# A change to a kernel

A Trainium2 kernel in Tile. Each change is traced through the code before it is run; then its result is given, and at the end why.

## The inputs

From the reference program:

~~~python
D_MODEL = 1024
BATCH = 1
SEQ = 256
DEPTH = 2
CTX_LEN = 256
GRID_W = 64
MLA_HEADS = 8
MLA_NOPE = 64
MLA_ROPE = 32
MLA_V = 64
MLA_QK = MLA_NOPE + MLA_ROPE
Q_LORA = 768
KV_LORA = 256
NA_HEADS = 8
NA_DIM = 64
NA_KH = 8
NA_KW = 16
D_FF = 4 * D_MODEL
N_BRANCH = 2
ROPE_BASE = 10000.0
ROPE_PAIRS = MLA_ROPE // 4
EPS = 1e-6
Q_BLOCK = 128
OFF_CQ = N_BRANCH * D_MODEL
OFF_CKV = OFF_CQ + Q_LORA
OFF_KR = OFF_CKV + KV_LORA
OFF_NA = OFF_KR + MLA_ROPE
IN_COLS = OFF_NA + 3 * NA_HEADS * NA_DIM
kernel_name = "hybrid_mla_natten_dit_trunk"
_drawn_inputs = setup_inputs
def setup_inputs(seed: int = 0) -> dict:
    key = jax.random.key(seed)
    ks = jax.random.split(key, 24)
    L = DEPTH
    gain = lambda k, n: 1.0 + _normal(k, (L, n), 0.1)
    return {
        "x": _normal(ks[0], (BATCH, SEQ, D_MODEL), 1.0),
        "c": _normal(ks[1], (BATCH, D_MODEL), 1.0),
        "ctx": _normal(ks[2], (BATCH, CTX_LEN, D_MODEL), 1.0),
        "c_ctx": _normal(ks[3], (D_MODEL,), 1.0),
        "w_ada": _normal(ks[4], (L, D_MODEL, 6 * D_MODEL), D_MODEL ** -0.5),
        "b_ada": _normal(ks[5], (L, 6 * D_MODEL), 0.02),
        "g_attn": gain(ks[6], D_MODEL),
        "w_in": _normal(ks[7], (L, D_MODEL, IN_COLS), D_MODEL ** -0.5),
        "g_qa": gain(ks[8], Q_LORA),
        "w_uq": _normal(ks[9], (L, Q_LORA, MLA_HEADS * MLA_QK), Q_LORA ** -0.5),
        "g_kva": gain(ks[10], KV_LORA),
        "w_ukv": _normal(ks[11], (L, KV_LORA, MLA_HEADS * (MLA_NOPE + MLA_V)), KV_LORA ** -0.5),
        "g_mla_q": gain(ks[12], MLA_QK),
        "g_mla_k": gain(ks[13], MLA_QK),
        "g_na_q": gain(ks[14], NA_DIM),
        "g_na_k": gain(ks[15], NA_DIM),
        "rpb": _normal(ks[16], (L, NA_HEADS, 2 * NA_KH - 1, 2 * NA_KW - 1), 0.1),
        "w_mla_o": _normal(ks[17], (L, MLA_HEADS * MLA_V, D_MODEL), (MLA_HEADS * MLA_V) ** -0.5),
        "w_na_o": _normal(ks[18], (L, NA_HEADS * NA_DIM, D_MODEL), (NA_HEADS * NA_DIM) ** -0.5),
        "w_out": _normal(ks[19], (L, D_MODEL, D_MODEL), D_MODEL ** -0.5),
        "g_mlp": gain(ks[20], D_MODEL),
        "w_ff1": _normal(ks[21], (L, D_MODEL, D_FF), D_MODEL ** -0.5),
        "w_ff2": _normal(ks[22], (L, D_FF, D_MODEL), D_FF ** -0.5),
    }
def setup_inputs(seed=0):
    import zlib
    import numpy as np
    out = dict(_drawn_inputs(seed))
    spreads = {}
    factors = {'g_attn': 3.37,
     'g_qa': 8.0,
     'g_kva': 3.461,
     'g_mla_q': 8.0,
     'g_mla_k': 8.0,
     'g_na_q': 8.0,
     'g_na_k': 8.0,
     'rpb': 8.0}
    for name, (base, spread) in spreads.items():
        noise = np.random.default_rng([zlib.crc32(name.encode()), seed]).standard_normal(out[name].shape)
        drawn = base * np.exp(spread * noise) if base else spread * noise
        out[name] = __import__('jax').numpy.asarray(drawn.astype(out[name].dtype))
    for name, factor in factors.items():
        out[name] = (out[name] * factor).astype(out[name].dtype)
    return out
~~~

## The kernel

This version passes the check below.

~~~python
from contextlib import ExitStack
import concourse.bass as bass
import concourse.tile as tile
from concourse import mybir
from concourse._compat import with_exitstack
F32 = mybir.dt.float32
F32R = mybir.dt.float32r
AF = mybir.ActivationFunctionType
ALU = mybir.AluOpType
AX = mybir.AxisListType.X
D = 1024
KD = 8
DEPTH = 2
LC = 256
LX = 256
TT = LC + LX
GW = 64
ROWS = LX // GW
NH = 8
NOPE = 64
RD = 32
HD = 64
QK = NOPE + RD
QL = 768
KVL = 256
DFF = 4096
OFF_CQ = 2 * D
OFF_CKV = OFF_CQ + QL
OFF_KR = OFF_CKV + KVL
OFF_NA = OFF_KR + RD
RW = 31
RPB = 15 * RW
EPS = 1e-6
NRAW, NHL, NTMP = 5, 3, 5
NG0 = 6
NSP = (3, 3, 3)
QSC = float(QK) ** -0.5
NSC = float(HD) ** -0.5
@with_exitstack
def trunk(ctx: ExitStack, tc, t):
    nc = tc.nc
    PSUM = bass.MemoryType.PSUM
    const = ctx.enter_context(tc.tile_pool(name="const", bufs=1))
    wp = ctx.enter_context(tc.tile_pool(name="w", bufs=1))
    act = ctx.enter_context(tc.tile_pool(name="act", bufs=1))
    sp = ctx.enter_context(tc.tile_pool(name="sp", bufs=1))
    pp = ctx.enter_context(tc.tile_pool(name="pp", bufs=1, space=PSUM))
    BANKS = {"A": 3, "B": 2, "C": 2, "D": 1}
    def ps(tag):
        return pp.tile([128, 512], F32, tag="ps" + tag, name="ps" + tag, bufs=BANKS[tag])
    cyc = [0]
    def psx():
        cyc[0] += 1
        return ps("ABACBAC"[cyc[0] % 7])
    ident = const.tile([128, 128], F32, name="ident")
    nc.sync.dma_start(out=ident, in_=t["ident"])
    rev = const.tile([128, 128], F32, name="rev")
    wmask = const.tile([128, GW], F32, name="wmask")
    ropec = const.tile([128, 2, 2, RD], F32, name="ropec")
    ropeq = const.tile([128, DEPTH, 2, 2, RD], F32, name="ropeq")
    gqr = const.tile([128, DEPTH, RD], F32, name="gqr")
    gkr = const.tile([128, DEPTH, RD], F32, name="gkr")
    gcm = const.tile([QK, DEPTH], F32, name="gcm")
    gcn = const.tile([128, DEPTH], F32, name="gcn")
    def bc(ap2d):
        return bass.AP(tensor=ap2d.tensor, offset=ap2d.offset, ap=[[0, 128]] + list(ap2d.ap))
    ones = const.tile([128, 4], F32, name="ones")
    nc.vector.memset(ones[:, 0:1], 1.0 / D)
    nc.vector.memset(ones[:, 1:2], 1.0 / QL)
    nc.vector.memset(ones[:, 2:3], 1.0 / KVL)
    nc.vector.memset(ones[:, 3:4], 1.0)
    mhalf = const.tile([128, 1], F32, name="mhalf")
    nc.vector.memset(mhalf, -0.5)
    NPR = 48 + 8 + 8 + 6 + 2
    prow = [const.tile([NPR, 128], F32, name=f"prow{l}") for l in range(DEPTH)]
    crow = const.tile([16, 128], F32, name="crow")
    pT = const.tile([128, DEPTH, NPR], F32, name="pT")
    cT = const.tile([128, 16], F32, name="cT")
    xT_d = tc.dram_tile([128, KD, TT], F32, name="xT_d")
    g_d = tc.dram_tile([128, 16, TT], F32, name="g_d")
    def mm3(out, sh, sl, mh, ml, first, last):
        nc.tensor.matmul(out, sh, mh, start=first, stop=False)
        nc.tensor.matmul(out, sh, ml, start=False, stop=False)
        nc.tensor.matmul(out, sl, mh, start=False, stop=last)
    def raw_tile():
        return wp.tile([128, 1024], F32, tag="raw", name="raw", bufs=NRAW)
    def hl_tile():
        hi = wp.tile([128, 1024], F32R, tag="whi", name="whi", bufs=NHL)
        lo = wp.tile([128, 1024], F32R, tag="wlo", name="wlo", bufs=NHL)
        return hi, lo
    def v3(tl, k, n):
        return tl[:, : k * n].rearrange("p (k n) -> p k n", k=k)
    def wraw(w, k0, kc, c0, cols, alt=None):
        raw = v3(alt() if alt else raw_tile(), kc, cols)
        nc.sync.dma_start(
            out=raw,
            in_=w[k0 * 128:(k0 + kc) * 128, c0:c0 + cols].rearrange("(k p) f -> p k f", p=128),
        )
        return raw
    def wsplit(src, k, n):
        hi, lo = hl_tile()
        hi, lo = v3(hi, k, n), v3(lo, k, n)
        nc.scalar.activation(out=hi, in_=src, func=AF.Copy)
        nc.vector.tensor_tensor(out=lo, in0=src, in1=hi.bitcast(F32), op=ALU.subtract)
        return hi, lo
    def proj_a(w, k0, kc, f0, nf, moves, cols, evac, bank=None):
        mh, ml = moves
        N = cols.stop - cols.start
        per = 8 // kc
        for f in range(0, nf, per):
            raw = wraw(w, k0, kc, (f0 + f) * 128, per * 128)
            h, lo = wsplit(raw, kc, per * 128)
            for j in range(per):
                fs = slice(j * 128, (j + 1) * 128)
                o = (ps(bank[(f + j) % len(bank)]) if bank else psx())[:, :N]
                for k in range(kc):
                    mm3(o, h[:, k, fs], lo[:, k, fs], mh(k)[:, cols], ml(k)[:, cols], k == 0, k == kc - 1)
                evac(f + j, o)
                flush()
                if side:
                    next(side[0], None)
    side = []
    def rsqrt(dst, src):
        n = 1
        for d in src.shape[1:]:
            n *= d
        e = mhalf[:, 0:1].to_broadcast([128, n])
        return nc.gpsimd.tensor_tensor(out=dst, in0=src, in1=e, op=ALU.pow)
    silu = const.tile([128, KD, 32], F32, name="silu")
    modT = [const.tile([128, 48, 2], F32, name=f"modT{l}") for l in range(DEPTH)]
    A1 = [const.tile([128, KD, 2], F32, name=f"A1_{l}") for l in range(DEPTH)]
    A2 = [const.tile([128, KD, 2], F32, name=f"A2_{l}") for l in range(DEPTH)]
    G1 = [const.tile([128, KD, 2], F32, name=f"G1_{l}") for l in range(DEPTH)]
    def mod_use(l, j, f, n, m):
        if j in (1, 4):
            go = 48 if j == 1 else 56
            A = (A1 if j == 1 else A2)[l]
            nc.vector.scalar_tensor_tensor(
                out=A[:, f:f + n, :], in0=m, scalar=1.0,
                in1=pT[:, l, go + f:go + f + n].unsqueeze(2).to_broadcast([128, n, 2]),
                op0=ALU.add, op1=ALU.mult)
        if j == 2:
            nc.vector.tensor_scalar(out=G1[l][:, f:f + n, :], in0=m, scalar1=0.5, scalar2=None, op0=ALU.mult)
    def ada_unit(l, j, f, bank="C", alt=None, defer=False):
        c0 = j * 8 + f
        o = ps(bank)
        for r in range(2):
            raw = wraw(t["w_ada"][l], r * 4, 4, c0 * 128, 256, alt)
            for g in range(4):
                k = r * 4 + g
                nc.tensor.matmul(
                    o[32 * g:32 * g + 32, :256], silu[:, k], raw[:, g],
                    start=(r == 0), stop=(r == 1),
                    tile_position=(0, 32 * g),
                )
        s = sp.tile([128, 256], F32, tag="ada", name="ada", bufs=2)
        nc.scalar.activation(out=s, in_=o[:, :256], func=AF.Copy)
        def second():
            o2 = ps(bank)
            for b in range(2):
                nc.tensor.transpose(o2[:, b * 128:(b + 1) * 128], s[:, b * 128:(b + 1) * 128], ident)
            m = modT[l][:, c0:c0 + 2, :]
            nc.vector.tensor_reduce(
                out=m, in_=o2[:, :256].rearrange("p (b g z) -> p b z g", b=2, g=4)[:, :, 0:2, :],
                op=ALU.add, axis=AX,
            )
            nc.vector.tensor_tensor(
                out=m, in0=m, in1=pT[:, l, c0:c0 + 2].unsqueeze(2).to_broadcast([128, 2, 2]), op=ALU.add)
            mod_use(l, j, f, 2, m)
        if not defer:
            return second()
        ada_late.append(second)
    ada_late = []
    def ada_side(l, parts, acc):
        for j in parts:
            a = acc()
            for k in range(KD):
                raw = wraw(t["w_ada"][l], k, 1, j * D, D)[:, 0]
                for z in range(2):
                    sc = silu[:, k, z:z + 1]
                    if k == 0:
                        nc.vector.tensor_scalar(out=a[:, z], in0=raw, scalar1=sc, scalar2=None, op0=ALU.mult)
                    else:
                        nc.vector.scalar_tensor_tensor(out=a[:, z], in0=raw, scalar=sc, in1=a[:, z],
                                                       op0=ALU.mult, op1=ALU.add)
                yield
            o = ps("C")
            for g in range(4):
                nc.tensor.matmul(o[32 * g:32 * g + 32, :], ones[:, 3:4].to_broadcast([128, 32]),
                                 a[:, g // 2, g % 2 * 512:g % 2 * 512 + 512], start=True, stop=True,
                                 tile_position=(0, 32 * g))
            s = sp.tile([128, TT], F32, tag="tmp", name="ada", bufs=NTMP)
            nc.scalar.activation(out=s, in_=o, func=AF.Copy)
            yield
            o = ps("C")
            for b in range(4):
                nc.tensor.transpose(o[:, b * 128:(b + 1) * 128], s[:, b * 128:(b + 1) * 128], ident)
            m = modT[l][:, j * 8:j * 8 + 8, :]
            o = o.rearrange("p (b z h i) -> p z h b i", b=4, z=2, h=2)[:, :, :, :, 0]
            for z in range(2):
                nc.vector.tensor_tensor(out=m[:, :, z].rearrange("p (h b) -> p h b", h=2), in0=o[:, z],
                                        in1=pT[:, l, j * 8:j * 8 + 8].rearrange("p (h b) -> p h b", h=2), op=ALU.add)
            mod_use(l, j, 0, 8, m)
            yield
    def r_tok(acc, T, col):
        nt = T // 128
        o = ps("D")
        for i in range(nt):
            nc.tensor.matmul(o[:, i:i + 1], acc[:, i * 128:(i + 1) * 128], ones[:, col:col + 1],
                             start=True, stop=True)
        ms = sp.tile([128, 4], F32, tag="ms", name="ms", bufs=2)
        nc.vector.tensor_scalar(out=ms[:, :nt], in0=o[:, :nt], scalar1=EPS, scalar2=None, op0=ALU.add)
        r = sp.tile([128, 4], F32, tag="rt", name="rt", bufs=4)
        rsqrt(r[:, :nt], ms[:, :nt])
        return r
    def r_bcast(r, T):
        o = ps("D")
        for i in range(T // 128):
            nc.tensor.matmul(o[:, i * 128:(i + 1) * 128], r[:, i:i + 1].to_broadcast([128, 128]), ident,
                             start=True, stop=True)
        return o
    def sumsq(xT, T):
        acc = sp.tile([128, TT], F32, tag="acc", name="acc", bufs=2)
        for k in range(KD):
            sq = sp.tile([128, TT], F32, tag="tmp", name="sq", bufs=NTMP)
            if k == 0:
                nc.scalar.activation(out=acc[:, :T], in_=xT[:, k, :], func=AF.Square)
            else:
                nc.scalar.activation(out=sq[:, :T], in_=xT[:, k, :], func=AF.Square)
                nc.vector.tensor_tensor(out=acc[:, :T], in0=acc[:, :T], in1=sq[:, :T], op=ALU.add)
        return acc
    def norm_apply(k, xT, R, A, SH, hh, hl, streams):
        T = streams[-1][1].stop
        u = sp.tile([128, TT], F32, tag="tmp", name="u", bufs=NTMP)
        for s, c in streams:
            nc.vector.scalar_tensor_tensor(out=u[:, c], in0=xT[:, k, c], scalar=A[:, k, s:s + 1],
                                           in1=R[:, c], op0=ALU.mult, op1=ALU.mult)
        for s, c in streams:
            nc.scalar.activation(out=hh[:, k, c], in_=u[:, c], func=AF.Identity, bias=SH[:, k, s:s + 1])
        for s, c in streams:
            nc.vector.scalar_tensor_tensor(out=hl[:, k, c], in0=u[:, c], scalar=SH[:, k, s:s + 1],
                                           in1=hh[:, k, c].bitcast(F32), op0=ALU.add, op1=ALU.subtract)
    def atile(tag, T=TT, dt=F32R, n=8):
        a = act.tile([128, 4096], dt, tag=tag, name=tag, bufs=2 if tag in "hG" else 1)
        return a[:, :n * T].rearrange("p (k n) -> p k n", k=n)
    def load_rows(l, eng):
        o = 0
        for src, n in ((t["b_ada"][l], 48), (t["g_attn"][l], 8), (t["g_mlp"][l], 8), (t["g_qa"][l], 6),
                       (t["g_kva"][l], 2)):
            eng.dma_start(out=prow[l][o:o + n, :], in_=src.rearrange("(r q) -> r q", q=128))
            o += n
    def rows_t(l):
        o = ps("D")
        nc.tensor.transpose(o[:, :NPR], prow[l], ident[:NPR, :NPR])
        nc.vector.tensor_copy(pT[:, l, :], o[:, :NPR])
    warm = const.tile([128, 1], F32, name="warm")
    nc.scalar.activation(out=warm, in_=mhalf, func=AF.Exp)
    nc.sync.dma_start(out=crow[0:8, :], in_=t["c"][0].rearrange("(r q) -> r q", q=128))
    nc.sync.dma_start(out=crow[8:16, :], in_=t["c_ctx"].rearrange("(r q) -> r q", q=128))
    pre_ctx = ExitStack()
    xpool = pre_ctx.enter_context(tc.tile_pool(name="pre", bufs=1))
    xT = xpool.tile([128, KD, TT], F32, name="xT")
    gcm2 = xpool.tile([NOPE, DEPTH], F32, name="gcm2")
    gcn2 = xpool.tile([128, DEPTH], F32, name="gcn2")
    xrow = act.tile([128, 4096], F32, tag="G", name="xrow", bufs=2).rearrange("p (i d) -> p i d", i=4)
    for i in range(4):
        src = t["ctx"] if i < 2 else t["x"]
        nc.gpsimd.dma_start(out=xrow[:, i], in_=src[0, (i % 2) * 128:(i % 2 + 1) * 128, :])
    load_rows(0, nc.scalar)
    o = ps("D")
    nc.tensor.transpose(o[:, :16], crow, ident[:16, :16])
    nc.vector.tensor_copy(cT, o[:, :16])
    nc.vector.memset(silu, 0.0)
    e = const.tile([128, 16], F32, name="e")
    nc.scalar.activation(out=e, in_=cT, func=AF.Exp, scale=-1.0)
    nc.vector.tensor_scalar(out=e, in0=e, scalar1=1.0, scalar2=None, op0=ALU.add)
    nc.vector.reciprocal(out=e, in_=e)
    for z in range(2):
        cs = slice(8 - 8 * z, 16 - 8 * z)
        nc.vector.tensor_tensor(out=silu[:, :, z], in0=cT[:, cs], in1=e[:, cs], op=ALU.mult)
    rows_t(0)
    def late_consts():
        dma = nc.gpsimd.dma_start
        dma(out=gqr, in_=bc(t["g_mla_q"][:, NOPE:QK]))
        dma(out=gkr, in_=bc(t["g_mla_k"][:, NOPE:QK]))
        dma(out=ropec, in_=t["rope"])
        dma(out=gcm[0:NOPE, :], in_=t["g_mla_q"][:, 0:NOPE].rearrange("l d -> d l"))
        dma(out=gcm2, in_=t["g_mla_k"][:, 0:NOPE].rearrange("l d -> d l"))
        for z in (0, HD):
            dma(out=gcn[z:z + HD, :], in_=t["g_na_q"].rearrange("l d -> d l"))
            dma(out=gcn2[z:z + HD, :], in_=t["g_na_k"].rearrange("l d -> d l"))
        dma(out=rev, in_=t["rev"])
        dma(out=wmask, in_=t["wmask"])
        load_rows(1, nc.gpsimd)
        keep, v = tc.keep_in_program_order, nc.vector
        keep(v.memset(gcm[NOPE:QK, :], 1.0))
        keep(v.tensor_scalar(out=gqr, in0=gqr, scalar1=QSC, scalar2=None, op0=ALU.mult))
        keep(v.scalar_tensor_tensor(out=gcm[0:NOPE], in0=gcm[0:NOPE], scalar=QSC, in1=gcm2, op0=ALU.mult, op1=ALU.mult))
        keep(v.scalar_tensor_tensor(out=gcn, in0=gcn, scalar=NSC, in1=gcn2, op0=ALU.mult, op1=ALU.mult))
        for l in range(DEPTH):
            keep(v.tensor_tensor(out=ropeq[:, l].rearrange("p a b d -> p (a b) d"),
                                 in0=ropec.rearrange("p a b d -> p (a b) d"),
                                 in1=gqr[:, l, :].unsqueeze(1).to_broadcast([128, 4, RD]), op=ALU.mult))
    ss0 = const.tile([128, 4], F32, name="ss0")
    for i in range(4):
        junk = xpool.tile([128, D], F32, tag="junk", name="junk", bufs=1)
        nc.scalar.activation(out=junk, in_=xrow[:, i], func=AF.Square, accum_out=ss0[:, i:i + 1])
    nc.vector.tensor_scalar(out=ss0, in0=ss0, scalar1=1.0 / D, scalar2=EPS, op0=ALU.mult, op1=ALU.add)
    r0 = sp.tile([128, 4], F32, tag="rt", name="rt", bufs=4)
    r0_ins = rsqrt(r0, ss0)
    R0p = r_bcast(r0, TT)
    R0 = sp.tile([128, TT], F32, tag="acc", name="R0", bufs=2)
    nc.scalar.activation(out=R0, in_=R0p, func=AF.Copy)
    def load_xT(k):
        o = ps("CD"[k % 2])
        for i in range(4):
            nc.tensor.transpose(o[:, i * 128:(i + 1) * 128], xrow[:, i, k * 128:(k + 1) * 128], ident)
        if k % 2:
            nc.vector.tensor_copy(xT[:, k, :], o)
        else:
            nc.scalar.activation(out=xT[:, k, :], in_=o, func=AF.Copy)
    spare = act.tile([128, 6144], F32, tag="M", name="spare", bufs=1).rearrange("p (i n) -> p i n", i=6)
    nalt = [0]
    def alt():
        nalt[0] += 1
        return spare[:, nalt[0] % 6]
    both = [(0, slice(0, LC)), (1, slice(LC, TT))]
    fill = []
    def filler(n, bank="C"):
        flush()
        for _ in range(min(n, len(fill))):
            ada_unit(*fill.pop(0), bank, None, True)
    def rms_x(xT, T, n):
        n = min(n, len(fill))
        left = list(range(6))
        if n:
            sp_ = act.tile([128, 6144], F32, tag="M", name="spare", bufs=1).rearrange("p (i n) -> p i n", i=6)
        def unit():
            if len(left) > 6 - 2 * n:
                ada_unit(*fill.pop(0), "C", lambda: sp_[:, left.pop(0)])
        acc = sumsq(xT, T)
        unit()
        r = r_tok(acc, T, 0)
        unit()
        R = r_bcast(r, T)
        unit()
        return R
    def flush():
        while ada_late:
            ada_late.pop(0)()
    for l in range(DEPTH):
        last = l == DEPTH - 1
        c_lat = slice(LC, TT)
        c_all = slice(0, TT)
        c_q = c_lat if last else c_all
        TQ = c_q.stop - c_q.start
        q0 = c_q.start // 128
        nq = TQ // 128
        w_in = t["w_in"][l]
        SH1, SH2, GT2 = modT[l][:, 0:8, :], modT[l][:, 24:32, :], modT[l][:, 40:48, :]
        if l == 0:
            R = R0
        else:
            R = rms_x(xT, TT, NSP[2])
        hh, hl = atile("h"), atile("h")
        cqp = [ps("A"), ps("A"), ps("A"), ps("B"), ps("B"), ps("C") if l else ps("C")]
        for kk in range(0, KD, 2):
            def ada2(k):
                if l == 0 and k < KD:
                    ada_unit(0, 1, k, "C", alt)
                    ada_unit(0, 0, k, "D", alt)
            if kk == 0:
                ada2(0)
            raws = [wraw(w_in, k, 1, OFF_CQ, QL) for k in (kk, kk + 1)]
            if l == 0 and kk == 0:
                for k in range(KD):
                    load_xT(k)
            ada2(kk + 2)
            for k, raw in zip((kk, kk + 1), raws):
                norm_apply(k, xT, R, A1[l], SH1, hh, hl, both)
                wh, wl = wsplit(raw, 1, QL)
                for f in range(6):
                    fs = slice(f * 128, (f + 1) * 128)
                    mm3(cqp[f][:, :TQ], wh[:, 0, fs], wl[:, 0, fs], hh[:, k, c_q], hl[:, k, c_q],
                        k == 0, k == KD - 1)
        if l == 0:
            fill += [(0, j, f) for j in (2, 4, 3, 5) for f in range(0, 8, 2)]
            fill += [(1, j, f) for j in (3, 5) for f in range(0, 8, 2)]
        if l == 0:
            with tc.issue_after(r0_ins.ins):
                late_consts()
        nc.sync.dma_start(out=xT_d, in_=xT)
        pre_ctx.close()
        ap_ctx = ExitStack()
        ap = ap_ctx.enter_context(tc.tile_pool(name=f"attn{l}", bufs=1))
        ch, cl = atile("G"), atile("G")
        def lat_evac(f, g, src, cols, acc, first):
            n = cols.stop - cols.start
            sq = acc if first else sp.tile([128, TT], F32, tag="tmp", name="sq", bufs=NTMP)
            nc.scalar.activation(out=sq[:, :n], in_=src, func=AF.Square)
            if not first:
                nc.vector.tensor_tensor(out=acc[:, :n], in0=acc[:, :n], in1=sq[:, :n], op=ALU.add)
            nc.scalar.activation(out=ch[:, f, cols], in_=src, func=AF.Copy, scale=g)
            nc.vector.scalar_tensor_tensor(out=cl[:, f, cols], in0=src, scalar=g,
                                           in1=ch[:, f, cols].bitcast(F32), op0=ALU.mult, op1=ALU.subtract)
        acck = sp.tile([128, TT], F32, tag="acc", name="acck", bufs=2)
        def ckv_evac(f, o):
            lat_evac(6 + f, pT[:, l, 70 + f:71 + f], o, c_all, acck, f == 0)
        mqk = act.tile([128, 6144], F32, tag="M", name="mqk", bufs=1)
        mqk = mqk.rearrange("p (t h d) -> p t h d", t=8, h=NH)
        mq, mk = mqk[:, 0:4], mqk[:, 4:8]
        mv = ap.tile([128, 4, NH, HD], F32, tag="v", name="mv", bufs=1)
        kr = ap.tile([128, 4, RD], F32, tag="kr", name="kr", bufs=1)
        krs = ap.tile([128, 4], F32, tag="krs", name="krs", bufs=1)
        def proj_b(load, nk, act_h, act_l, toks, N, evac):
            tiles = [load(i) for i in range(nk)]
            total = sum(len(x[2]) for x in tiles)
            for p0 in range(0, len(toks), 2):
                pair = toks[p0:p0 + 2]
                outs = [ps("A")[:, :N] for _ in pair]
                n = 0
                for wh, wl, ks in tiles:
                    for j, k in enumerate(ks):
                        for o, tk in zip(outs, pair):
                            cs = slice(tk * 128, (tk + 1) * 128)
                            mm3(o, act_h(k)[:, cs], act_l(k)[:, cs], wh[:, j], wl[:, j], n == 0, n == total - 1)
                        n += 1
                for o, tk in zip(outs, pair):
                    evac(tk, o)
        H = lambda k: hh[:, k]
        Lo = lambda k: hl[:, k]
        def loader(w, k0, c0, W, kper, kc):
            def f(i):
                raw = wraw(w, k0 + i * kper, kper, c0, W)
                h, lo = wsplit(raw, kper, W)
                return h, lo, list(range(i * kper, (i + 1) * kper))
            return f
        def small(tag, n=8, bufs=4):
            return sp.tile([128, n], F32, tag=tag, name=tag, bufs=bufs)
        def sqt():
            return sp.tile([128, TT], F32, tag="tmp", name="sq", bufs=NTMP)
        def head_ss(dst, src, n, dim, scale=1.0):
            sq = sqt()[:, :n * dim].rearrange("p (h d) -> p h d", h=n)
            nc.scalar.activation(out=sq, in_=src, func=AF.Square, scale=scale)
            nc.vector.tensor_reduce(out=dst, in_=sq, op=ALU.add, axis=AX)
        def fin_r(dst, ss, dim):
            nc.gpsimd.tensor_scalar(out=ss, in0=ss, scalar1=1.0 / dim, scalar2=EPS, op0=ALU.mult, op1=ALU.add)
            rsqrt(dst, ss)
        def hstat(name):
            return ap.tile([128, 4, NH], F32, name=name)
        def rope(z, tab, lt, n):
            a = sp.tile([128, 256], F32, tag="ro", name="ro", bufs=2)[:, :n * RD].rearrange("p (h d) -> p h d", h=n)
            b = sp.tile([128, 256], F32, tag="ro", name="ro", bufs=2)[:, :n * RD].rearrange("p (h d) -> p h d", h=n)
            cs = tab[:, lt, 0, :].unsqueeze(1).to_broadcast([128, n, RD])
            sn = tab[:, lt, 1, :].unsqueeze(1).to_broadcast([128, n, RD])
            nc.gpsimd.tensor_tensor(out=a, in0=z, in1=cs, op=ALU.mult)
            nc.gpsimd.tensor_tensor(out=b, in0=z, in1=sn, op=ALU.mult)
            for half in range(2):
                zz = z[:, :, half * 16:(half + 1) * 16]
                aa = a[:, :, half * 16:(half + 1) * 16]
                bb = b[:, :, half * 16:(half + 1) * 16]
                nc.gpsimd.tensor_tensor(out=zz[:, :, 0:8], in0=aa[:, :, 0:8], in1=bb[:, :, 8:16], op=ALU.add)
                nc.gpsimd.tensor_tensor(out=zz[:, :, 8:16], in0=aa[:, :, 8:16], in1=bb[:, :, 0:8], op=ALU.add)
        def kr_evac(o):
            z = sp.tile([128, TT], F32, tag="tmp", name="krT", bufs=NTMP)
            nc.scalar.activation(out=z[:RD, :], in_=o[:RD, :], func=AF.Copy)
            krT.append(z)
        krT = []
        def kr_tok():
            z = krT[0]
            o2 = ps("D")
            for tk in range(4):
                nc.tensor.transpose(o2[:, tk * RD:(tk + 1) * RD], z[:RD, tk * 128:(tk + 1) * 128], ident[:RD, :RD])
            o2 = o2[:, :4 * RD].rearrange("p (t d) -> p t d", t=4)
            sq = sqt()[:, :4 * RD].rearrange("p (t d) -> p t d", t=4)
            nc.scalar.activation(out=sq, in_=o2, func=AF.Square)
            nc.vector.tensor_reduce(out=krs, in_=sq, op=ALU.add, axis=AX)
            nc.vector.tensor_tensor(out=kr, in0=o2, in1=gkr[:, l, :].unsqueeze(1).to_broadcast([128, 4, RD]),
                                    op=ALU.mult)
            for lt in range(2):
                rope(kr[:, 2 + lt:3 + lt, :], ropec, lt, 1)
        proj_a(w_in, 0, KD, OFF_CKV // 128, 3, (H, Lo), c_all, lambda f, o: ckv_evac(f, o) if f < 2 else kr_evac(o),
               "CDC")
        accq = sp.tile([128, TT], F32, tag="acc", name="accq", bufs=2)
        for f in range(6):
            lat_evac(f, pT[:, l, 64 + f:65 + f], cqp[f][:, :TQ], c_q, accq, f == 0)
        rq = r_tok(accq, TQ, 1)
        rk = r_tok(acck, TT, 2)
        def gate_evac(f, o):
            g = sp.tile([128, TT], F32, tag="tmp", name="g", bufs=NTMP)
            nc.scalar.activation(out=g[:, :TQ], in_=o, func=AF.Tanh, scale=0.5)
            nc.scalar.dma_start(out=g_d[:, f, :TQ], in_=g[:, :TQ])
        ngate = [0]
        def gates(n, bank="A"):
            for _ in range(n):
                f = ngate[0]
                proj_a(w_in, 0, KD, f, 1, (H, Lo), c_q, lambda _, o: gate_evac(f, o), bank)
                ngate[0] += 1
                if l == 0:
                    filler(1, "A")
        qrs, krr, krz = hstat("qrs"), hstat("krr"), hstat("krz")
        def q_stat(tk):
            fin_r(qrs[:, tk, :], qrs[:, tk, :], QK)
            nc.gpsimd.tensor_scalar(out=qrs[:, tk, :], in0=qrs[:, tk, :], scalar1=rq[:, tk - q0:tk - q0 + 1],
                                    scalar2=0.0, op0=ALU.mult, op1=ALU.add)
        def q_fin(tk):
            z = mq[:, tk, :, NOPE:QK]
            if tk >= 2:
                rope(z, ropeq[:, l], tk - 2, NH)
            else:
                nc.gpsimd.tensor_tensor(out=z, in0=z, in1=gqr[:, l, :].unsqueeze(1).to_broadcast([128, NH, RD]),
                                        op=ALU.mult)
        def k_stat(tk):
            ss = krr[:, tk, :]
            nc.gpsimd.tensor_scalar(out=ss, in0=ss, scalar1=krs[:, tk:tk + 1], scalar2=0.0, op0=ALU.add, op1=ALU.add)
            fin_r(krr[:, tk, :], ss, QK)
            nc.gpsimd.tensor_scalar(out=krz[:, tk, :], in0=krr[:, tk, :], scalar1=rk[:, tk:tk + 1], scalar2=0.0,
                                    op0=ALU.mult, op1=ALU.add)
        for h0, n in ((0, 3), (3, 3), (6, 2)):
            def evac(tk, o):
                dst = mq[:, tk, h0:h0 + n, :]
                nc.scalar.activation(out=dst, in_=o.rearrange("p (h d) -> p h d", h=n), func=AF.Copy)
                head_ss(qrs[:, tk, h0:h0 + n], dst, n, QK, rq[:, tk - q0:tk - q0 + 1])
                if h0 == 6:
                    q_stat(tk)
            proj_b(loader(t["w_uq"][l], 0, h0 * QK, n * QK, 3, 2), 2, lambda k: ch[:, k], lambda k: cl[:, k],
                   list(range(q0, 4)), n * QK, evac)
            if h0 == 0:
                kr_tok()
        for hf in range(2):
            def evac(tk, o):
                hs = slice(hf * 4, (hf + 1) * 4)
                src = o.rearrange("p (h d) -> p h d", h=4)
                rs = rk[:, tk:tk + 1]
                dst = mk[:, tk, hs, 0:NOPE]
                nc.vector.tensor_copy(dst, src[:, :, 0:NOPE])
                nc.scalar.activation(out=mv[:, tk, hs, :], in_=src[:, :, NOPE:128], func=AF.Copy, scale=rs)
                head_ss(krr[:, tk, hs], dst, 4, NOPE, rs)
                if hf == 1:
                    k_stat(tk)
            proj_b(loader(t["w_ukv"][l], 0, hf * 512, 512, 2, 1), 1, lambda k: ch[:, 6 + k], lambda k: cl[:, 6 + k],
                   [0, 1, 2, 3], 512, evac)
        def k_fin(tk):
            z = mk[:, tk, :, 0:NOPE]
            nc.gpsimd.tensor_tensor(out=z, in0=z, in1=krz[:, tk, :].unsqueeze(2).to_broadcast([128, NH, NOPE]),
                                    op=ALU.mult)
            nc.gpsimd.tensor_tensor(out=mk[:, tk, :, NOPE:QK], in0=kr[:, tk, :].unsqueeze(1).to_broadcast([128, NH, RD]),
                                    in1=krr[:, tk, :].unsqueeze(2).to_broadcast([128, NH, RD]), op=ALU.mult)
        for tk in range(4):
            k_fin(tk)
        for tk in range(q0, 4):
            q_fin(tk)
        gates(NG0, "B")
        def qk_tile():
            return ap.tile([128, 512], F32R, tag="qk", name="qk", bufs=8)
        def split_ps(hi, lo, src, g=None):
            if g is None:
                nc.scalar.activation(out=hi, in_=src, func=AF.Copy)
                nc.vector.tensor_tensor(out=lo, in0=src, in1=hi.bitcast(F32), op=ALU.subtract)
            else:
                nc.scalar.activation(out=hi, in_=src, func=AF.Copy, scale=g)
                nc.vector.scalar_tensor_tensor(out=lo, in0=src, scalar=g, in1=hi.bitcast(F32),
                                               op0=ALU.mult, op1=ALU.subtract)
        def prep_mla(h):
            o = ps("C")
            for tk in range(q0, 4):
                nc.tensor.transpose(o[:QK, tk * 128:(tk + 1) * 128], mq[:, tk, h, :], ident)
            qh, ql = qk_tile(), qk_tile()
            split_ps(qh[:QK, c_q], ql[:QK, c_q], o[:QK, c_q], gcm[:, l:l + 1])
            o = ps("C")
            for tk in range(4):
                nc.tensor.transpose(o[:QK, tk * 128:(tk + 1) * 128], mk[:, tk, h, :], ident)
            kh, kl = qk_tile(), qk_tile()
            split_ps(kh[:QK, :], kl[:QK, :], o[:QK, :])
            return qh, ql, kh, kl, h
        def score_mla(o, p, tk, K):
            qh, ql, kh, kl, _ = p
            cs = slice(tk * 128, (tk + 1) * 128)
            mm3(o, qh[:QK, cs], ql[:QK, cs], kh[:QK, :K], kl[:QK, :K], True, True)
        na_pair = {}
        def prep_na(h):
            if h % 2 == 0:
                cs = slice(h * HD, (h + 2) * HD)
                o = ps("C")
                for tk in range(q0, 4):
                    nc.tensor.transpose(o[:, tk * 128:(tk + 1) * 128], nqk[:, tk, cs], rev if tk >= 2 else ident)
                qh, ql = qk_tile(), qk_tile()
                split_ps(qh[:, c_q], ql[:, c_q], o[:, c_q], gcn[:, l:l + 1])
                o = ps("C")
                for tk in range(4):
                    nc.tensor.transpose(o[:, tk * 128:(tk + 1) * 128], nqk[:, 4 + tk, cs], ident)
                kh, kl = qk_tile(), qk_tile()
                split_ps(kh, kl, o)
                na_pair[0] = (qh, ql, kh, kl)
            bias = ap.tile([128, 2, ROWS, GW], F32, tag="bias", name="bias", bufs=2)
            for row in range(ROWS):
                src = bass.AP(tensor=t["rpb"].tensor, offset=(l * NH + h) * RPB + (7 - row) * RW + 15 - (GW - 1),
                              ap=[[1, GW], [RW, ROWS], [1, GW]])
                pr = (row % 2) * 64
                nc.sync.dma_start(out=bias[pr:pr + 64, row // 2], in_=src)
            nc.gpsimd.tensor_tensor(out=bias.rearrange("p a i j -> p (a i) j"), in0=bias.rearrange("p a i j -> p (a i) j"),
                                    in1=wmask.unsqueeze(1).to_broadcast([128, 2 * ROWS, GW]), op=ALU.add)
            return na_pair[0] + (bias, (h % 2) * HD)
        def score_na(o, p, tk, K):
            qh, ql, kh, kl, bias, z = p
            cs = slice(tk * 128, (tk + 1) * 128)
            zs = slice(z, z + HD)
            mm3(o, qh[zs, cs], ql[zs, cs], kh[zs, :K], kl[zs, :K], True, True)
            if tk >= 2:
                b = bias[:, tk - 2].rearrange("p i j -> p (i j)")
                nc.vector.tensor_tensor(out=o[:, LC:TT], in0=o[:, LC:TT], in1=b, op=ALU.add)
        def soft(p, score, toks, K, perm):
            P = []
            for tk in toks:
                o = ps("B")[:, :K]
                score(o, p, tk, K)
                nm = small("nm", 1)
                nc.vector.tensor_reduce(out=nm, in_=o, op=ALU.max, axis=AX, negate=True)
                pt = ap.tile([128, TT], F32, tag="P", name="P", bufs=4)
                s = small("sm", 1)
                sc = 1.0
                if score is score_mla:
                    sc = qrs[:, tk, p[4]:p[4] + 1]
                    nm2 = small("nm2", 1)
                    nc.vector.tensor_tensor(out=nm2, in0=nm, in1=sc, op=ALU.mult)
                    nm = nm2
                nc.scalar.activation(out=pt[:, :K], in_=o, func=AF.Exp, bias=nm, scale=sc, accum_out=s)
                ri = small("ri", 1)
                nc.vector.reciprocal(out=ri, in_=s)
                nc.vector.tensor_scalar(out=pt[:, :K], in0=pt[:, :K], scalar1=ri, scalar2=None, op0=ALU.mult)
                P.append(pt)
            out = []
            for kp in range(K // 256):
                o = ps("C")
                for kt in range(2):
                    for i, pt in enumerate(P):
                        nc.tensor.transpose(o[:, kt * 256 + i * 128:kt * 256 + (i + 1) * 128],
                                            pt[:, (kp * 2 + kt) * 128:(kp * 2 + kt + 1) * 128], perm if K == TT else ident)
                pT_ = ap.tile([128, 2, 256], F32, tag="PT", name="PT", bufs=4)
                if kp == 0:
                    nc.scalar.activation(out=pT_, in_=o.rearrange("p (a n) -> p a n", a=2), func=AF.Copy)
                else:
                    nc.vector.tensor_copy(pT_, o.rearrange("p (a n) -> p a n", a=2))
                out.append(pT_)
            return out
        def attend(prep, score, vsel, ev, perm):
            groups = ([] if last else [([0, 1], LC, 0)]) + [([2, 3], TT, 1)]
            nxt = prep(0)
            for hp in range(NH // 2):
                pa = nxt
                pb = prep(2 * hp + 1)
                yo = ps("D")
                for gi, (toks, K, st) in enumerate(groups):
                    ta = soft(pa, score, toks, K, perm)
                    if gi == len(groups) - 1 and hp < NH // 2 - 1:
                        nxt = prep(2 * hp + 2)
                    tb = soft(pb, score, toks, K, perm)
                    oc = slice(st * 256, (st + 1) * 256)
                    nkt = K // 128
                    for kt in range(nkt):
                        def av(z, tr):
                            return nc.tensor.matmul(
                                yo[z * 64:(z + 1) * 64, oc], vsel(kt, 2 * hp + z), tr[kt // 2][:, kt % 2, :],
                                start=kt == 0, stop=kt == nkt - 1, tile_position=(0, z * 64))
                        first = av(1, tb)
                        with tc.issue_after(first.ins):
                            av(0, ta)
                ev(hp, yo[:, c_q])
        yv = act.tile([128, 4096], F32, tag="G", name="yv", bufs=2)
        y1 = yv[:, :2048].rearrange("p (k n) -> p k n", k=4)
        nv = yv[:, 2048:].rearrange("p (t n) -> p t n", t=4)
        def ev_y1(hp, o):
            nc.scalar.activation(out=y1[:, hp, c_q], in_=o, func=AF.Copy)
        attend(prep_mla, score_mla, lambda kt, h: mv[:, kt, h, :], ev_y1, ident)
        nqk = act.tile([128, 4096], F32, tag="G", name="nqk", bufs=2).rearrange("p (t n) -> p t n", t=8)
        nrs = ap.tile([128, 8, NH], F32, name="nrs")
        def chunk_na(part, half, toks):
            def evac(tk, o):
                cs = slice(half * 256, (half + 1) * 256)
                if part == 2:
                    nc.scalar.activation(out=nv[:, tk, cs], in_=o, func=AF.Copy)
                    return
                i = 4 * part + tk
                nc.scalar.activation(out=nqk[:, i, cs], in_=o, func=AF.Copy)
                head_ss(nrs[:, i, half * 4:half * 4 + 4], nqk[:, i, cs].rearrange("p (h d) -> p h d", h=4), 4, HD)
                if half == 1:
                    fin_r(nrs[:, i, :], nrs[:, i, :], HD)
                    z = nqk[:, i, :].rearrange("p (h d) -> p h d", h=NH)
                    nc.gpsimd.tensor_tensor(out=z, in0=z, in1=nrs[:, i, :].unsqueeze(2).to_broadcast([128, NH, HD]),
                                            op=ALU.mult)
            proj_b(loader(w_in, 0, OFF_NA + part * 512 + half * 256, 256, 4, 8), 2, H, Lo, toks, 256, evac)
        for part in (1, 0, 2):
            for half in range(2):
                chunk_na(part, half, list(range(q0, 4)) if part == 0 else [0, 1, 2, 3])
        ym = act.tile([128, 6144], F32R, tag="M", name="ym", bufs=1).rearrange("p (z k n) -> p z k n", z=3, k=4)
        nc.scalar.activation(out=ym[:, 2, :, c_q], in_=y1[:, :, c_q], func=AF.Copy)
        def ev_y2(hp, o):
            nc.scalar.activation(out=ym[:, 0, hp, c_q], in_=o, func=AF.Copy)
            nc.vector.tensor_tensor(out=ym[:, 1, hp, c_q], in0=o, in1=ym[:, 0, hp, c_q].bitcast(F32), op=ALU.subtract)
        attend(prep_na, score_na, lambda kt, h: nv[:, kt, h * HD:(h + 1) * HD], ev_y2, rev)
        gates(16 - ngate[0])
        ap_ctx.close()
        po_ctx = ExitStack()
        po = po_ctx.enter_context(tc.tile_pool(name=f"post{l}", bufs=1))
        xT = po.tile([128, KD, TQ], F32, name="xT")
        gh, gl = atile("h", TQ), atile("h", TQ)
        y1l = po.tile([128, 4096], F32R, tag="fl", name="y1l", bufs=1)[:, :2048].rearrange("p (k n) -> p k n", k=4)
        for k in range(4):
            nc.vector.tensor_tensor(out=y1l[:, k, c_q], in0=y1[:, k, c_q], in1=ym[:, 2, k, c_q].bitcast(F32),
                                    op=ALU.subtract)
        wa, wb = t["w_mla_o"][l], t["w_na_o"][l]
        ys = ((lambda k: ym[:, 2, k, c_q], lambda k: y1l[:, k, c_q]), (lambda k: ym[:, 0, k, c_q], lambda k: ym[:, 1, k, c_q]))
        for f in range(0, 8, 2):
            if f == 4:
                nc.scalar.dma_start(out=xT, in_=xT_d[:, :, c_q])
            wab = [wsplit(wraw(w_, 0, 4, f * 128, 256), 4, 256) for w_ in (wa, wb)]
            for j in range(2):
                zs = [None, None]
                fs = slice(j * 128, (j + 1) * 128)
                g2 = po.tile([128, 2, TT], F32, tag="g2", name="g2", bufs=2)
                nc.scalar.dma_start(out=g2[:, :, :TQ], in_=g_d[:, f + j:f + j + 9:8, :TQ])
                for b in (1, 0):
                    (h, lo), (yh, yl) = wab[b], ys[b]
                    o = psx()[:, :TQ]
                    for k in range(4):
                        mm3(o, h[:, k, fs], lo[:, k, fs], yh(k), yl(k), k == 0, k == 3)
                    zs[b] = o
                for b in range(2):
                    nc.vector.scalar_tensor_tensor(out=g2[:, b, :TQ], in0=g2[:, b, :TQ], scalar=1.0, in1=zs[b],
                                                   op0=ALU.add, op1=ALU.mult)
                m = sp.tile([128, TT], F32, tag="tmp", name="m", bufs=NTMP)
                nc.gpsimd.tensor_tensor(out=m[:, :TQ], in0=g2[:, 0, :TQ], in1=g2[:, 1, :TQ], op=ALU.add)
                nc.scalar.activation(out=gh[:, f + j, :], in_=m[:, :TQ], func=AF.Copy)
                nc.gpsimd.tensor_tensor(out=gl[:, f + j, :], in0=m[:, :TQ], in1=gh[:, f + j, :].bitcast(F32),
                                        op=ALU.subtract)
        streams = [(1, slice(0, LX))] if last else both
        loc = slice(0, TQ)
        def res_add(gate):
            def f_(f, o):
                for s, c in streams:
                    nc.vector.scalar_tensor_tensor(out=xT[:, f, c], in0=o[:, c], scalar=gate[:, f, s:s + 1],
                                                   in1=xT[:, f, c], op0=ALU.mult, op1=ALU.add)
            return f_
        proj_a(t["w_out"][l], 0, KD, 0, 8, (lambda k: gh[:, k], lambda k: gl[:, k]), loc, res_add(G1[l]))
        if l == 0:
            rows_t(1)
        R = rms_x(xT, TQ, NSP[l])
        mh, ml = atile("G", TQ), atile("G", TQ)
        for k in range(KD):
            norm_apply(k, xT, R, A2[l], SH2, mh, ml, streams)
        def ff1(g):
            if g % 2 == 1:
                ah, al = atile("h", TQ), atile("h", TQ)
            else:
                ah = act.tile([128, 4096], F32R, tag="M", name="fa", bufs=1)[:, :8 * TQ].rearrange("p (k n) -> p k n", k=8)
                al = po.tile([128, 4096], F32R, tag="fl", name="fl", bufs=1)[:, :8 * TQ].rearrange("p (k n) -> p k n", k=8)
            def ev(f, o):
                r = sp.tile([128, TT], F32, tag="tmp", name="r", bufs=NTMP)
                nc.scalar.activation(out=r[:, :TQ], in_=o, func=AF.Relu)
                s = sp.tile([128, TT], F32, tag="tmp", name="s", bufs=NTMP)
                nc.vector.tensor_tensor(out=s[:, :TQ], in0=r[:, :TQ], in1=r[:, :TQ], op=ALU.mult)
                nc.scalar.activation(out=ah[:, f, :], in_=s[:, :TQ], func=AF.Copy)
                nc.gpsimd.tensor_tensor(out=al[:, f, :], in0=s[:, :TQ], in1=ah[:, f, :].bitcast(F32), op=ALU.subtract)
            proj_a(t["w_ff1"][l], 0, KD, g * 8, 8, (lambda k: mh[:, k], lambda k: ml[:, k]), loc, ev)
            return ah, al
        if last:
            xo = [po.tile([128, D], F32, tag="xo", name="xo", bufs=2) for _ in range(2)]
        def emit_out(f):
            o = ps("C")
            for i in range(2):
                nc.tensor.transpose(o[:, i * 128:(i + 1) * 128], xT[:, f, i * 128:(i + 1) * 128], ident)
            for i in range(2):
                nc.vector.tensor_copy(xo[i][:, f * 128:(f + 1) * 128], o[:, i * 128:(i + 1) * 128])
                if f % 4 == 3:
                    cs = slice((f - 3) * 128, (f + 1) * 128)
                    (nc.sync, nc.scalar)[i].dma_start(out=t["out"][0, i * 128:(i + 1) * 128, cs], in_=xo[i][:, cs])
        def ff2(g, a):
            add = res_add(GT2)
            def ev(f, o):
                add(f, o)
                if last and g == 3 and f:
                    emit_out(f - 1)
            proj_a(t["w_ff2"][l], g * 8, 8, 0, 8, (lambda k: a[0][:, k], lambda k: a[1][:, k]), loc, ev)
            if last and g == 3:
                emit_out(KD - 1)
        if l == 0:
            acc1 = lambda: po.tile([128, 2, D], F32, tag="ada", name="ada", bufs=1)
            side.append(ada_side(1, (1, 0, 2, 4), acc1))
        prev = ff1(0)
        for g in range(1, 4):
            cur = ff1(g)
            ff2(g - 1, prev)
            prev = cur
        ff2(3, prev)
        flush()
        side.clear()
        pre_ctx = po_ctx
    po_ctx.close()
_INS = ["x", "c", "ctx", "c_ctx", "w_ada", "b_ada", "g_attn", "w_in", "g_qa", "w_uq", "g_kva", "w_ukv",
        "g_mla_q", "g_mla_k", "g_na_q", "g_na_k", "rpb", "w_mla_o", "w_na_o", "w_out", "g_mlp", "w_ff1", "w_ff2"]
def _consts():
    import numpy as np
    pairs = RD // 4
    inv = (np.float32(10000.0) ** (-np.arange(pairs, dtype=np.float32) / np.float32(pairs))).astype(np.float32)
    tok = np.arange(LX)
    ar = (tok // GW).astype(np.float32)[:, None] * inv
    ac = (tok % GW).astype(np.float32)[:, None] * inv
    cr, sr, cc, sc = (f(a).astype(np.float32) for a in (ar, ac) for f in (np.cos, np.sin))
    C = np.concatenate([cr, cr, cc, cc], 1)
    S = np.concatenate([sr, -sr, sc, -sc], 1)
    rope = np.stack([C, S], 1).reshape(2, 128, 2, RD).transpose(1, 0, 2, 3)
    col = np.arange(GW)
    st = np.clip(col - 8, 0, GW - 16)
    ok = (col[None, :] >= st[:, None]) & (col[None, :] < st[:, None] + 16)
    m = np.where(ok, np.float32(0), np.float32(-1e30)).astype(np.float32)[::-1]
    z = np.zeros((GW, GW), np.float32)
    j = np.eye(GW, dtype=np.float32)[::-1]
    return {
        "ident": np.eye(128, dtype=np.float32),
        "rev": np.ascontiguousarray(np.block([[j, z], [z, j]]), np.float32),
        "rope": np.ascontiguousarray(rope, np.float32),
        "wmask": np.ascontiguousarray(np.concatenate([m, m], 0)),
    }
def kernel(**inputs):
    import numpy as _np
    import concourse.bacc as _bacc
    import concourse.tile as _tile
    from concourse import mybir as _mybir
    from concourse.bass_utils import run_bass_kernel_spmd as _run
    nc = _bacc.Bacc("TRN2", target_bir_lowering=False, num_devices=1)
    arrays, t = {}, {}
    src = {n: _np.ascontiguousarray(inputs[n]) for n in _INS}
    src.update(_consts())
    for name, a in src.items():
        arrays[f"in_{name}_dram"] = a
        t[name] = nc.dram_tensor(f"in_{name}_dram", a.shape, _mybir.dt.from_np(a.dtype), kind="ExternalInput").ap()
    t["out"] = nc.dram_tensor("out_0_dram", (1, LX, D), F32, kind="ExternalOutput").ap()
    with _tile.TileContext(nc) as tc:
        trunk(tc, t)
    r = _run(nc, [arrays], core_ids=[0])
    return r.results[0]["out_0_dram"]
~~~

## The check

Each version is built for the chip and then run in the instruction-level simulator with its race detector on. The run must end, and the outputs must be finite and agree with the reference within bounds. A version can fail by a data race, a semaphore race, a deadlock, NaN or inf, wrong values, a read of memory that it has not written, or a refusal by the build. The simulator fills memory that was never written with NaN and refuses most reads of bytes that still belong to an earlier tile. Tile gives a tile its slot at its first write; tiles of one tag take their slots in the order in which the code first writes them, while other ready work may be reordered; a deadlock over slots is found when the kernel is built. The race detector takes semaphore waits and drains, with what follows from them, as order. Queue order serves between TensorE's matmuls and transposes, except in the row-tile case below; on another engine it does not order a compute instruction's write after an earlier compute instruction's read, whatever the distance. It also counts as data races, when nothing orders them, two engines on one PSUM bank and 32-partition quadrant, reads included; two matmuls from different row tiles of one tiling mode into one bank and quadrant; and two Pool instructions in which different Q7 cores both read or both write the same 16 partitions, the cores being counted from each operand's start partition. A wait on an engine's compute instruction covers its earlier compute instructions. Most reads of SBUF or PSUM bytes last written under another tensor's name are refused, padding included.

## Change 1, to the kernel above

~~~diff
--- before.py
+++ after.py
@@ -171,8 +171,8 @@
             return second()
         ada_late.append(second)
     ada_late = []
-    def ada_side(l, parts, acc):
-        for j in parts:
+    def ada_side(parts, acc):
+        for l, j in parts:
             a = acc()
             for k in range(KD):
                 raw = wraw(t["w_ada"][l], k, 1, j * D, D)[:, 0]
@@ -384,7 +384,7 @@
                     mm3(cqp[f][:, :TQ], wh[:, 0, fs], wl[:, 0, fs], hh[:, k, c_q], hl[:, k, c_q],
                         k == 0, k == KD - 1)
         if l == 0:
-            fill += [(0, j, f) for j in (2, 4, 3, 5) for f in range(0, 8, 2)]
+            fill += [(0, 3, f) for f in range(0, 8, 2)]
             fill += [(1, j, f) for j in (3, 5) for f in range(0, 8, 2)]
         if l == 0:
             with tc.issue_after(r0_ins.ins):
@@ -496,7 +496,7 @@
                 f = ngate[0]
                 proj_a(w_in, 0, KD, f, 1, (H, Lo), c_q, lambda _, o: gate_evac(f, o), bank)
                 ngate[0] += 1
-                if l == 0:
+                if ngate[0] > NG0 and fill[:1] and fill[0][0] == l == 0:
                     filler(1, "A")
         qrs, krr, krz = hstat("qrs"), hstat("krr"), hstat("krz")
         def q_stat(tk):
@@ -689,6 +689,11 @@
                     nc.gpsimd.tensor_tensor(out=z, in0=z, in1=nrs[:, i, :].unsqueeze(2).to_broadcast([128, NH, HD]),
                                             op=ALU.mult)
             proj_b(loader(w_in, 0, OFF_NA + part * 512 + half * 256, 256, 4, 8), 2, H, Lo, toks, 256, evac)
+            if side:
+                next(side[0], None)
+                next(side[0], None)
+        if l == 0:
+            side.append(ada_side(((0, 2), (0, 4)), lambda: ap.tile([128, 2, D], F32, tag="v", name="ada", bufs=1)))
         for part in (1, 0, 2):
             for half in range(2):
                 chunk_na(part, half, list(range(q0, 4)) if part == 0 else [0, 1, 2, 3])
@@ -699,6 +704,9 @@
             nc.vector.tensor_tensor(out=ym[:, 1, hp, c_q], in0=o, in1=ym[:, 0, hp, c_q].bitcast(F32), op=ALU.subtract)
         attend(prep_na, score_na, lambda kt, h: nv[:, kt, h * HD:(h + 1) * HD], ev_y2, rev)
         gates(16 - ngate[0])
+        if side:
+            for _ in side.pop():
+                pass
         ap_ctx.close()
         po_ctx = ExitStack()
         po = po_ctx.enter_context(tc.tile_pool(name=f"post{l}", bufs=1))
@@ -785,7 +793,7 @@
                 emit_out(KD - 1)
         if l == 0:
             acc1 = lambda: po.tile([128, 2, D], F32, tag="ada", name="ada", bufs=1)
-            side.append(ada_side(1, (1, 0, 2, 4), acc1))
+            side.append(ada_side(((0, 5), (1, 1), (1, 0), (1, 2), (1, 4)), acc1))
         prev = ff1(0)
         for g in range(1, 4):
             cur = ff1(g)
~~~

### Trace

1. The hunks, in order.
   - `ada_side(parts, acc)` now takes `(l, j)` pairs; the body is unchanged.
   - `fill` loses `(0, j, f)` for j = 2, 4, 5 and keeps four `(0,3,f)` units plus eight layer-1 units.
   - `gates` calls `filler(1, "A")` only if `ngate[0] > NG0` and the head of `fill` belongs to layer 0 at l == 0.
   - `chunk_na` advances `side` twice per call. At l == 0 a generator for `(0,2)`, `(0,4)` is appended, with accumulator `[128,2,D]` in pool `ap`, tag "v", bufs 1.
   - After the last gates, `side.pop()` is drained before `ap_ctx.close()`.
   - The MLP generator gains `(0,5)` at its front.

2. Signature. `for l, j in parts` makes `l` local to the generator. It indexes `t["w_ada"][l]`, `modT[l]`, `pT[:, l, ...]` and `mod_use(l, ...)`, so layer-0 pairs write layer-0 tiles. Both call sites pass pairs. Closed.

3. Do all the modulation columns still get written? Layer 0: j = 1 and j = 0 come from `ada2`, unchanged. j = 3 comes from `fill`, j = 2 and 4 from the attention generator, j = 5 from the MLP generator. Layer 1: j = 3 and 5 come from `fill`, j = 1, 0, 2, 4 from the MLP generator. All twelve are covered once.

4. `fill` trips. The first `gates(NG0, "B")` leaves `ngate` at 6, and `6 > 6` is false, so no unit runs. In `gates(10)`, `ngate` = 7, 8, 9, 10 pop `(0,3,0)`, `(0,3,2)`, `(0,3,4)`, `(0,3,6)`. At 11 the head is `(1,3,0)`, so `fill[0][0] == l` is false and popping stops. Eight entries remain. The `rms_x` calls take 3 after w_out at l = 0, 3 at the head of l = 1, and min(3, 2) = 2 after w_out at l = 1: all eight. At l = 1 the `== 0` half of the chain is false, so gates cannot consume them.
   Each deferred `second` is run by the `flush()` inside the next gate's `proj_a`; the fourth is run at gate 11. SH2 of layer 0 is complete before `norm_apply` reads it.

5. Layer-1 `fill` timing: `(1,3,*)` is popped as 3 in layer 0 and 1 at the head of layer 1, ahead of the layer-1 SH2 read. `(1,5,*)` ends in the last `rms_x`, ahead of `ff2`. Closed.

6. Generator length. Each part yields 8 times over k, once after the copy to `s`, once after `mod_use`: 10. Two parts make 20. Six `chunk_na` calls give 12 advances. `gates(10)` runs `proj_a` with `per = 1` ten times, each doing `next(side[0], None)`: 10 more. The total of 22 covers 20, the default `None` absorbs the end, and the drain loop finds nothing left. `G1[0]` and `A2[0]` are therefore written before w_out and before `norm_apply`.

7. Tag "v". `mv` is `[128,4,8,64]` fp32: 2048 x 4 = 8192 bytes. The accumulator is `[128,2,1024]`: also 8192 bytes. The slot does not grow. Could `mv` still be read after the accumulator takes it? The only reader is `lambda kt, h: mv[:, kt, h, :]` in `attend(prep_mla, ...)`, which ends before `side.append`. The NA attention reads `nv`, inside `yv`. The first write, `tensor_scalar(out=a[:, z], ...)`, is later in program order, so the release of `mv` with its waits stands before it.

8. Stale bytes in the accumulator? At k = 0 both z = 0 and z = 1 are written over all 1024 columns; k = 1..7 read and rewrite these. The matmuls read `a[:, g // 2, 512-column half]`, all written under that tile. Closed by the k == 0 branch.

9. Second accumulator. After advance 10 part `(0,2)` is done; advance 11 calls `acc()` again and writes k = 0, advance 12 k = 1. It needs the first accumulator's last readers, the four matmuls of advance 9, which are already issued and depend on nothing later. The tile stays live through the NA attention, which uses no "v" tile. Gates carry k = 2..7 as advances 13 to 18, then 19 and 20. No cycle.

10. Other slots. `raw` has 5 buffers; each chunk takes two, then two side rows of `[128,1024]`. A side row's reader is VectorE, waiting at most for the MLA attention, which asks for no later raw. `s` uses "tmp" with 5 buffers: created at advance 9 and read at 10 within one chunk; for the second part, created at gate 7 and read at gate 8, with one `g` between. "C" has two banks, and each `o` is evacuated in its own advance. No slot waits on a later writer.

11. PSUM hazards. The four matmuls use `tile_position=(0, 32 * g)`: same row tile, different column tiles, disjoint quadrants of one bank, each `start=True`. The Trainium skill's PSUM page allows different column tiles in one bank and limits a start's clearing to the quadrants written, so the groups do not erase each other. The NA scores with 64-row operands at partitions 0 or 64 go to "B", not "C". Filler units use "A" with the full row range, as gate matmuls do.

12. Operands. `tensor_scalar` and `scalar_tensor_tensor` read SBUF raws starting at partition 0 and `silu[:, k, z:z + 1]`. The final add has one PSUM input `o` and one SBUF input `pT`, so the page's limit of one PSUM tensor input on VectorE holds. All operands start in quadrant 0.

13. Pool lifetime. Could the lambda see the layer-1 `ap`? The generator ends before `ap_ctx.close()` of layer 0, per step 6. `side` is then empty, so w_out's `proj_a` skips it, and `side[0]` in the MLP is the new generator.

14. MLP generator. Five parts are 50 advances; `ff1` and `ff2` supply 8 x 8 = 64. `(0,5)` ends at advance 10, inside `ff1(1)`; the first GT2 read is the `ff2(0)` evacuation after advance 16. Ordering is right. `(1,4)` ends at 50, before `side.clear()`. `rows_t(1)` precedes it all.

15. Forecast. The riskiest access is the accumulator's first write into `mv`'s slot; it closes because the last `mv` reader is in the earlier `attend(prep_mla, ...)`. The riskiest timing, GT2 in `ff2(0)`, closes at 10 against 16 advances. No fault found; a pass is expected.

Verdict before the run: it passes the check (chance of passing: 92 in 100).

### Result

The version passed the check.

## Why change 1 passed

A near version read memory that it had not written, or went out of bounds:

~~~text
RuntimeError: Attempt to read data for sbuf tensor pT_90 (id: 20) accessed memory that's uninitialized
~~~

From that version to this one:

~~~diff
--- before.py
+++ after.py
@@ -497,5 +497,5 @@
                 proj_a(w_in, 0, KD, f, 1, (H, Lo), c_q, lambda _, o: gate_evac(f, o), bank)
                 ngate[0] += 1
-                if l == 0 and ngate[0] > 6:
+                if ngate[0] > NG0 and fill[:1] and fill[0][0] == l == 0:
                     filler(1, "A")
         qrs, krr, krz = hstat("qrs"), hstat("krr"), hstat("krz")
~~~

The version holds because no layer-1 modulation unit runs before its row of `pT` exists. `second()` in `ada_unit` reads `pT[:, l, c0:c0 + 2]`. For layer 1 that row is written only by `rows_t(1)`, which follows layer 0's w_out projection.

The change cuts `fill` from 16 layer-0 entries to four, then eight layer-1 entries. Gates 7 to 16 give ten chances to pop. The near version's `if l == 0 and ngate[0] > 6:` tests the loop's layer, not the entry's. Its gates 7 to 10 take `(0,3,*)`, and gate 11 takes `(1,3,0)`. The `flush()` in gate 12 then likely makes the read of `pT[:, 1, 24:26]`, which is unwritten. The message names `pT_90` as uninitialized; it does not print the reading instruction.

Here `fill[0][0] == l == 0` looks at the head entry, so popping stops after gate 10. The eight layer-1 entries wait for `rms_x`, whose first call comes after `rows_t(1)`. In the kernel before the change, a count protected this: 16 gates used exactly 16 layer-0 entries.

The deciding rule comes from the check as described and from the message: most reads of memory never written are refused, as the near version's was.

On a chip. No chip run of this version is shown, and a pass in the simulator leaves that open.

The trace in hindsight. The forecast was right. Step 4 decided it: it ran the new condition and found popping stops after four units. It did not say why an early pop would fail: `pT[:, 1]` has no writer before `rows_t(1)`. Step 14's "`rows_t(1)` precedes it all" covers only the MLP generator.

Step 10 is false in "created at gate 7 and read at gate 8": with step 4's numbering, advances 19 and 20 fall at gates 13 and 14, the seventh and eighth of the ten. The conclusion about the "tmp" slots stands. Its "each chunk takes two, then two side rows" is also false for the fifth chunk, whose advances 9 and 10 load no row; that only lowers the demand on "raw".

The pass settles in the simulator the reuse of `mv`'s slot. The 20-of-22 advance count follows from the code alone, since the drain loop would run any advances that were left. No step rested on left-out lines.

To carry over. When a work queue mixing layers is shortened, recount how many entries each drain point can pop, and check that the table row each popped entry reads has been written by then.
